# A change to a kernel

A Trainium2 kernel in Tile for eight cores. Each change is traced through the code before it is run; then its result is given, and at the end why.

## The inputs

From the reference program:

~~~python
D_MODEL = 1024
BATCH = 1
SEQ = 2048
DEPTH = 1
N_META = 16
RWKV_WIDTH = D_MODEL // 2
HEAD_DIM = 64
RWKV_HEADS = RWKV_WIDTH // HEAD_DIM
W_LORA = 64
A_LORA = 64
G_LORA = 128
RWKV_PROJ = 3 * RWKV_WIDTH + W_LORA + A_LORA + G_LORA
RWKV_SPLITS = [RWKV_WIDTH, 2 * RWKV_WIDTH, 3 * RWKV_WIDTH, 3 * RWKV_WIDTH + W_LORA, 3 * RWKV_WIDTH + W_LORA + A_LORA]
GN_EPS = 64e-5
S5_WIDTH = D_MODEL // 2
S5_GROUP = 16
S5_GROUPS = S5_WIDTH // S5_GROUP
S5_STATE = 64
N_BRANCH = 2
PROJ_WIDTH = RWKV_PROJ + S5_WIDTH + N_BRANCH * D_MODEL
D_FF = 2816
CONV_W = 3
RMS_EPS = 1e-6
kernel_name = "rwkv7_s5_gated_hybrid_block"
~~~

The reference program's inputs, by name, type and shape, before any split over the cores:

~~~text
x: bfloat16 [1, 2048, 1024]
meta_tokens: bfloat16 [16, 1024]
norm_mix_pre: bfloat16 [1, 1024]
norm_mix_post: bfloat16 [1, 1024]
w_in: bfloat16 [1, 1024, 4352]
rwkv_shift_mu: bfloat16 [1, 1792]
rwkv_w0: bfloat16 [1, 512]
rwkv_w_up: bfloat16 [1, 64, 512]
rwkv_a0: bfloat16 [1, 512]
rwkv_a_up: bfloat16 [1, 64, 512]
rwkv_g_up: bfloat16 [1, 128, 512]
rwkv_k_k: bfloat16 [1, 512]
rwkv_k_a: bfloat16 [1, 512]
rwkv_r_k: bfloat16 [1, 8, 64]
rwkv_ln_gain: bfloat16 [1, 512]
rwkv_ln_bias: bfloat16 [1, 512]
rwkv_w_branch: bfloat16 [1, 512, 1024]
s5_lambda_re: bfloat16 [1, 32, 64]
s5_lambda_im: bfloat16 [1, 32, 64]
s5_log_dt: bfloat16 [1, 32]
s5_b_re: bfloat16 [1, 32, 64, 16]
s5_b_im: bfloat16 [1, 32, 64, 16]
s5_c_re: bfloat16 [1, 32, 16, 64]
s5_c_im: bfloat16 [1, 32, 16, 64]
s5_d: bfloat16 [1, 512]
s5_w_glu: bfloat16 [1, 512, 2048]
w_out: bfloat16 [1, 1024, 1024]
norm_ffn_pre: bfloat16 [1, 1024]
norm_ffn_post: bfloat16 [1, 1024]
ffn_w_up: bfloat16 [1, 1024, 5632]
ffn_conv_w: bfloat16 [1, 3, 2816]
ffn_conv_b: bfloat16 [1, 2816]
ffn_w_down: bfloat16 [1, 2816, 1024]
~~~

## The kernel

This version passes the check below. Parts that the changes do not touch are left out, as marked.

~~~python
import contextlib
import numpy as np
import ml_dtypes
from concourse import bass, mybir
from concourse.libnrt import PhysicalAddress, get_dma_mask_from_physical, logical_to_physical_core_id
from concourse.kernels.custom_comms.mesh import tile_mesh_allgather_device, tile_mesh_alltoall_device
F32 = mybir.dt.float32
BF = mybir.dt.bfloat16
ACT = mybir.ActivationFunctionType
OP = mybir.AluOpType
KAPPA = float(np.exp(-0.5) / 2)
NJ = 34
NC5 = 258
GROUPS = [list(range(8))]
DBG = None
def input_shard_spec():
    a = ("core_a", "core_b", "hbm")
    return {
        "s5_lambda_re": (None, a, None),
        "s5_lambda_im": (None, a, None),
        "s5_log_dt": (None, a),
        "s5_b_re": (None, a, None, None),
        "s5_b_im": (None, a, None, None),
        "s5_c_re": (None, a, None, None),
        "s5_c_im": (None, a, None, None),
        "s5_d": (None, a),
    }
def behind(tc, ins, *others):
    for o in others:
        kind = mybir.DependencyClass.NoSync if o.ins.engine == ins.ins.engine else mybir.DependencyClass.Sync
        tc.add_manual_dep(ins.ins, o.ins.name, mybir.DependencyInfo(kind, mybir.DependencyReason.DATA), reason="order")
    return ins
def chip_core(arm, rank):
    phys = logical_to_physical_core_id(arm.logical - arm.logical % 8 + rank, arm.node_id_4)
    pa = PhysicalAddress.from_phys(phys, node_id=arm.node_id_4)
    return pa, get_dma_mask_from_physical(arm.pa.phys, phys)
def exchange(tc, every, mine, stream, split=False):
    with tc.collective(replica_groups=GROUPS, shared_outs=[every], sems=1, stream=stream) as cc:
        (sem,) = cc.sems
# ... lines 40 to 107 left out
def kernel(tc, ins, outs):
    nc = tc.nc
    V, S, G, T = nc.vector, nc.scalar, nc.gpsimd, nc.tensor
# ... lines 111 to 117 left out
    with es:
        cp = es.enter_context(tc.sbuf_pool(name="const", bufs=1))
        wp = es.enter_context(tc.sbuf_pool(name="w", bufs=1))
        ap_ = es.enter_context(tc.sbuf_pool(name="act", bufs=1))
        tp = es.enter_context(tc.sbuf_pool(name="tmp", bufs=2))
# ... lines 123 to 132 left out
        dp = es.enter_context(tc.tile_pool(name="dram", bufs=1, space=bass.MemoryType.DRAM))
        es.enter_context(nc.allow_low_precision(reason="bf16"))
        def ps(dt=F32, n=512):
            return pp.tile([128, n], dt, name="ps", tag="ps", bufs=5)
        def pf(dt=F32, n=512):
            return pp.tile([128, n], dt, name="pf", tag="pf", bufs=2)
        def pg_(dt=F32, n=512):
            return pp.tile([128, n], dt, name="pg", tag="pg", bufs=1)
        def dbg(name, ap):
            if DBG is not None:
                DBG(nc, name, ap)
        x = ins["x"][0]
        xm = [n1.tile([128, 1024], BF, name="xm%d" % i) for i in range(2)]
        xb = n1.tile([17, 2, 1024], BF, name="xb")
        xh = n1.tile([17, 1024], BF, name="xh")
        idb = cp.tile([128, 128], BF, name="idb")
        tb = cp.tile([128, tab_np.shape[1]], BF, name="tb")
        st = cp.tile([128, stab_np.shape[1]], F32, name="st")
# ... lines 151 to 157 left out
        C = {n: tb[:, 128 * i:128 * i + 128] for i, n in enumerate(names)}
        SC = {n: st[:, i:i + 1] for i, n in enumerate(sn)}
        o_ = len(sn)
        PW = st[:, o_:o_ + 36]
# ... lines 162 to 164 left out
        ident = idb[:]
        w8 = {}
        def wload(name, dram_ap, nk, cols, eng=None, after=None):
            t = wp.tile([128, 4096], BF, name="w8", tag="w8", bufs=4)
            v = t[:, 0:nk * cols].rearrange("p (k c) -> p k c", k=nk)
            d = (eng or nc.sync).dma_start(out=v, in_=dram_ap.rearrange("(k p) c -> p k c", p=128))
            if after is not None:
                behind(tc, d, *after)
            w8[name] = v
            return v
        w_in = ins["w_in"][0]
        sx = s5_load_lambda(nc, ins, s5t)
        rows0 = cp.tile([128, 128], BF, name="rows0")
        rows1 = cp.tile([128, 128], BF, name="rows1")
        rows2 = cp.tile([128, 128], BF, name="rows2")
# ... lines 180 to 183 left out
        for rt_, params in ((rows0, [("gpre", "norm_mix_pre", 8, nc.scalar), ("mu", "rwkv_shift_mu", 14, nc.scalar), ("w0", "rwkv_w0", 4, nc.sync), ("a0", "rwkv_a0", 4, nc.sync)]),
                            (rows2, [("kk", "rwkv_k_k", 4, G), ("ka", "rwkv_k_a", 4, G), ("rk", "rwkv_r_k", 4, G), ("lg", "rwkv_ln_gain", 4, G), ("lb", "rwkv_ln_bias", 4, G),
                                     ("gmp", "norm_mix_post", 8, G), ("gfp", "norm_ffn_pre", 8, G)])):
            r0 = 0
# ... lines 188 to 196 left out
        ones = cp.tile([128, 128], BF, name="ones")
        V.memset(ones[:], 1.0)
        inv = cp.tile([128, 2], BF, name="inv")
        V.memset(inv[:, 0:1], 1.0 / 1024)
        V.memset(inv[:, 1:2], 2.0 / 1024)
        wup = cp.tile([128, 512], BF, name="wup")
        aup = cp.tile([128, 512], BF, name="aup")
        gup = cp.tile([128, 512], BF, name="gup")
# ... lines 205 to 207 left out
        nc.sync.dma_start(out=aup[64:128, :], in_=ins["rwkv_a_up"][0])
        wload("lora", w_in[:, 1536:1792], 8, 256)
        nc.sync.dma_start(out=jrow, in_=stab_d[:, o_ + 36:o_ + 295])
        wload("k", w_in[:, 512:1024], 8, 512)
        wload("r", w_in[:, 0:512], 8, 512)
        nc.sync.dma_start(out=tb[:], in_=tab_d[:, :])
        wload("v", w_in[:, 1024:1536], 8, 512)
        wload("u", w_in[:, 1792:2304], 8, 512)
        wload("g0", w_in[:, 2304:2816], 8, 512)
        nc.sync.dma_start(out=gup[:], in_=ins["rwkv_g_up"][0])
        nc.sync.dma_start(out=rows1[0:66, :], in_=ins["ffn_conv_w"][0].rearrange("w (t c) -> (w t) c", c=128))
        nc.sync.dma_start(out=rows1[66:88, :], in_=ins["ffn_conv_b"][0].rearrange("(t c) -> t c", c=128))
        PD = cp.tile([128, 40], F32, name="PD")
        V.memset(PD[:, 30:31], 1e-6)
        V.memset(PD[:, 31:32], 64e-5)
        eps6 = PD[:, 30:31]
        epsg = PD[:, 31:32]
        hnT = ap_.tile([128, 8, 273], BF, name="hnT")
        hT = ap_.tile([128, 8, 258], BF, name="hT")
        ss = n1.tile([128, 3], F32, name="ss")
        V.memset(ss[:], 1.0)
        wrm = n1.tile([128, 1], F32, name="wrm")
        S.activation(wrm[:], PD[:, 30:31], ACT.Sqrt)
        hns = [n1.tile([128, 1024], BF, name="hn%d" % i) for i in range(3)]
        slot = (pidv + 7) // 8
        V.tensor_copy(xh[:], xb[:, bass.ds(slot, 1), :].rearrange("p o f -> p (o f)"))
        tiles = [(xm[0], 128, 17), (xm[1], 128, 145), (xh, 17, 0)]
        V.tensor_tensor_reduce(hns[0][:], xm[0][:], xm[0][:], 1.0, 0.0, OP.mult, OP.add, accum_out=ss[:, 0:1])
        S.activation(hns[1][:], xm[1][:], ACT.Square, accum_out=ss[:, 1:2])
        S.activation(hns[2][0:17, :], xh[:], ACT.Square, accum_out=ss[0:17, 2:3])
        S.activation(ss[:], ss[:], ACT.Sqrt, bias=eps6, scale=1.0 / 1024)
        V.reciprocal(ss[:], ss[:])
        pts1 = []
# ... lines 241 to 247 left out
        P0 = cp.tile([128, 128], F32, name="P0")
        pt = pf(BF, 1024)
        T.transpose(pt[:, 0:128], rows0[:], ident)
        V.tensor_copy(P0[:, 0:30], pt[:, 0:30])
        def par(nm, i):
            return pars(nm, i, 1)
        def pars(nm, i, n):
            b, o = off[nm]
            return P0[:, 64 * b + o + i:64 * b + o + i + n]
# ... lines 257 to 260 left out
        for k in range(4, 8):
            S.activation(hnT[:, k, 145:273], pts1[1][:, 128 * k:128 * k + 128], ACT.Copy, scale=par("gpre", k))
        dbg("hnT", hnT)
        V.tensor_scalar(PD[:, 0:14], pars("mu", 0, 14), -1.0, 1.0, OP.mult, OP.add)
        V.tensor_scalar(PD[:, 14:18], pars("w0", 0, 4), 0.5, None, OP.mult)
        V.tensor_scalar(PD[:, 18:22], pars("a0", 0, 4), 0.5, None, OP.mult)
        def proj(w, m, c0=0, c1=273, ps=ps):
            pt = ps()
            for k in range(8):
                T.matmul(pt[:, 0:c1 - c0], w[:, k, 128 * m:128 * m + 128], hnT[:, k, c0:c1], start=k == 0, stop=k == 7)
            return pt
        def shift(pt, mi, out, n=272):
            q = tp.tile([128, 272], F32, name="q")
            S.activation(q[:, 0:n], pt[:, 1:1 + n], ACT.Copy, scale=PD[:, mi:mi + 1])
            V.scalar_tensor_tensor(out, pt[:, 0:n], par("mu", mi), q[:, 0:n], OP.mult, OP.add)
        zb1 = s5t.tile([128, 2], F32, name="zb1")
# ... lines 277 to 279 left out
        wa = rp.tile([128, 272], BF, name="wa")
        gd = rp.tile([128, 272], BF, name="gd")
        pt = proj(w8["lora"], 0)
        shift(pt, 12, wa[:])
        S.activation(wa[0:64, :], wa[0:64, :], ACT.Tanh)
        pt = proj(w8["lora"], 1)
# ... lines 286 to 291 left out
        SEG = [(0, 128, 0), (128, 128, 129), (256, 16, 258)]
        thw = pr.tile([128, 4, 275], F32, name="thw", tag="fA")
        G.memset(thw[:], 0.0)
        rst = pr.tile([128, 4, 275], F32, name="rst", tag="fB")
        G.memset(rst[:], 1.0)
        for (_, _, q0) in SEG:
            G.memset(rst[:, :, q0:q0 + 1], 0.0)
        tha = pr.tile([128, 4, 272], BF, name="tha")
# ... lines 300 to 308 left out
        cw = pr.tile([128, 4, 275], F32, name="cw")
        V.tensor_tensor_scan(cw.rearrange("p m t -> p (m t)"), rst.rearrange("p m t -> p (m t)"), thw.rearrange("p m t -> p (m t)"), 0.0, OP.mult, OP.add)
        Ew = pr.tile([128, 4, 275], F32, name="Ew", tag="fB")
        Ei = pr.tile([128, 4, 275], F32, name="Ei", tag="fA")
        S.activation(Ew[:], cw[:], ACT.Exp, scale=-KAPPA)
        S.activation(Ei[:], cw[:], ACT.Exp, scale=KAPPA)
        pt = pf(BF, 1024)
# ... lines 316 to 319 left out
        blk2 = cp.tile([128, 2], BF, name="blk2")
        V.tensor_copy(blk2[:], C["blk"].rearrange("p (h x) -> p h x", x=64)[:, :, 0])
        zer = cp.tile([128, 128], BF, name="zer")
        V.memset(zer[:], 0.0)
        blk2k = cp.tile([128, 4, 2], BF, name="blk2k")
        kk2 = cp.tile([128, 4], F32, name="kk2")
        V.tensor_tensor(kk2[:], pars("kk", 0, 4), pars("kk", 0, 4), OP.mult)
        V.tensor_tensor(blk2k[:], blk2.unsqueeze(1).to_broadcast([128, 4, 2]), kk2.unsqueeze(2).to_broadcast([128, 4, 2]), OP.mult)
        kr_ = pr.tile([128, 4, 272], BF, name="kr_")
        vv = rp.tile([128, 4, 272], BF, name="vv")
        rr = pr.tile([128, 4, 272], BF, name="rr")
        for m in range(4):
            shift(proj(w8["k"], m), 4 + m, kr_[:, m, :])
        kkn = pr.tile([128, 4, 272], BF, name="kkn")
        kst = ps()
        for m in range(4):
            sq = pr.tile([128, 272], BF, name="kksq", bufs=4)
# ... lines 337 to 339 left out
        nr = pr.tile([128, 24], F32, name="nr")
# ... lines 341 to 344 left out
        nrb = pr.tile([128, 24], BF, name="nrb")
# ... lines 346 to 355 left out
        kp = pr.tile([128, 4, 272], BF, name="kp")
        bb = pr.tile([128, 4, 272], BF, name="bb")
# ... lines 358 to 361 left out
        V.tensor_tensor(bb[:], tha[:], kkn[:], OP.mult)
        dbg("kkn", kkn)
        dbg("kp", kp)
        dbg("vv", vv)
        dbg("rr", rr)
        dbg("cw", cw)
        AR, BK, RT, BKH = [], [], [], []
        dec = rp.tile([128, 2, 4], F32, name="dec")
        for ci, (t0, L, q0) in enumerate(SEG):
            ar = rp.tile([128, 4, 2, L], BF, name="ar%d" % ci)
            bk = rp.tile([128, 4, 2, L], BF, name="bk%d" % ci)
# ... lines 373 to 378 left out
            rt = rp.tile([128, 4, L], BF, name="rt%d" % ci)
            G.tensor_tensor(rt[:], ar[:, :, 1, :], C["drow"][:, 0:L].unsqueeze(1).to_broadcast([128, 4, L]), OP.mult)
            RT.append(rt)
            if ci < 2:
                V.tensor_copy(dec[:, ci, :], Ew[:, :, q0 + 128])
                bh = rp.tile([128, 4, 2, 128], BF, name="bh%d" % ci)
# ... lines 385 to 387 left out
        for m in range(4):
            shift(proj(w8["v"], m), 8 + m, vv[:, m, :])
        for i, (xt, n, c0) in enumerate(tiles):
            pt = pf(BF, 1024)
            for k in range(8):
                T.transpose(pt[:, 128 * k:128 * k + n], xt[0:n, 128 * k:128 * k + 128], ident[0:n, 0:n])
            pv_ = pt.rearrange("p (k t) -> p k t", k=8)
            if i == 2:
                S.copy(hT[:, :, 0:2], pv_[:, :, 15:17])
            else:
                S.copy(hT[:, :, c0 - 15:c0 - 15 + n], pv_[:, :, 0:n])
        us = s5p.tile([128, 4, 8, NJ], BF, name="us", tag="s1")
        for m in range(4):
            pt = proj(w8["u"], m, 1, 273, pf)
            S.copy(us[:, m], pt[:, 0:272].rearrange("p (j s) -> p s j", s=8))
        u_d = dp.tile([512, 272], BF, name="u_d")
        nc.sync.dma_start(out=u_d.rearrange("(m p) x -> p m x", p=128), in_=us.rearrange("p m s j -> p m (s j)"))
        U5 = s5p.tile([128, 32, NJ], BF, name="U5", tag="s2")
        for s_ in range(8):
            nc.sync.dma_start(out=U5[16 * s_:16 * s_ + 16], in_=u_d.rearrange("(g h) (s j) -> s h g j", h=16, s=8)[s_])
        wload("g1", w_in[:, 2816:3328], 8, 512)
        wload("g2", w_in[:, 3328:3840], 8, 512)
        UA = s5p.tile([128, 8, 4, NJ], BF, name="UA", tag="s3")
        tile_mesh_alltoall_device(tc, UA.rearrange("p r g j -> p r (g j)"), U5.rearrange("p (r g) j -> p r (g j)", g=4), replica_groups=GROUPS)
        Cmat = cp.tile([128, 128], BF, name="Cmat")
        V.scalar_tensor_tensor(Cmat[:], C["blk"], -1.0 / 64, ident, OP.mult, OP.add)
        bon = rp.tile([128, 4, 258], BF, name="bon")
        rks = []
        for m in range(4):
            rk = tp.tile([128, 258], BF, name="rkp", tag="b1", bufs=4)
            V.scalar_tensor_tensor(rk[:], rr[:, m, 14:272], par("rk", m), kp[:, m, 14:272], OP.mult, OP.mult)
            rks.append(rk)
        gates = ap_.tile([128, 16, 258], BF, name="gates")
        def gate_unit(j):
            pt = proj(w8["g%d" % (j // 4)], j % 4, 15, 273, pg_)
            S.activation(gates[:, j, :], pt[:, 0:258], ACT.Sigmoid)
        def side():
            yield
            yield
            for m in range(4):
                pt = pf()
                T.matmul(pt[:, 0:258], C["blk"], rks[m][:], start=True, stop=True)
                V.tensor_tensor(bon[:, m, :], pt[:, 0:258], vv[:, m, 14:272], OP.mult)
                yield
            yield from par5
            for _ in range(12):
                yield
            for _ in s5_main(nc, tc, s5p, tp, pf, C, UA, sx, dbg):
                yield
                yield
        def fill():
            for j in range(12):
                gate_unit(j)
                if j == 3:
                    wload("g3", w_in[:, 3840:4352], 8, 512)
                if j == NB - 1:
                    yield
            wload("glu1", ins["s5_w_glu"][0][:, 1024:2048], 4, 1024)
            wload("glu0", ins["s5_w_glu"][0][:, 0:1024], 4, 1024)
            for j in range(12, 16):
                gate_unit(j)
            yield
        NB = 8
        e_pr.close()
        e_n1.close()
        e_ch = contextlib.ExitStack()
        ch = e_ch.enter_context(tc.sbuf_pool(name="chain", bufs=1, side="right", reuse_waits="tile"))
        RPT = rp.tile([128, 4, 272], BF, name="RPT")
        YL = rp.tile([128, 4, 272], F32, name="YL")
        EX = rp.tile([128, 4, 128], BF, name="EX")
        gg = rp.tile([128, 4, 258], BF, name="gg")
        PHI = [None, rp.tile([128, 4, 128], BF, name="phi1"), rp.tile([128, 4, 128], BF, name="phi2")]
        PSI = [None, rp.tile([128, 4, 128], BF, name="psi1"), rp.tile([128, 4, 128], BF, name="psi2")]
        def solve(ci, L, heads, tt, tn, res):
            H = len(heads)
            W = H * L
            Nb = ch.tile([128, H, L], BF, name="Nb" + tn)
            for e in sorted({e for e, _ in heads}):
                hs = [(i, p) for i, (ee, p) in enumerate(heads) if ee == e]
                sl = slice(64 * e, 64 * e + 64)
                if L == 128:
                    for i, p in hs:
                        pt = ps()
                        T.matmul(pt[:, 0:256], BK[ci][sl, p, 0, :], AR[ci][sl, p].rearrange("p a t -> p (a t)"), start=True, stop=True)
                        T.matmul(pt[:, 256:512], BK[ci][sl, p, 1, :], AR[ci][sl, p].rearrange("p a t -> p (a t)"), start=True, stop=True)
                        V.tensor_tensor(tt[:, i, :], pt[:, :], mask512, OP.mult)
                else:
                    pt = ps()
                    for i, p in hs:
                        o = 4 * L * p
                        T.matmul(pt[0:L, o:o + 2 * L], BK[ci][sl, p, 0, :], AR[ci][sl, p].rearrange("p a t -> p (a t)"), start=True, stop=True)
                        T.matmul(pt[0:L, o + 2 * L:o + 4 * L], BK[ci][sl, p, 1, :], AR[ci][sl, p].rearrange("p a t -> p (a t)"), start=True, stop=True)
                    for i, p in hs:
                        o = 4 * L * p
                        V.tensor_tensor(tt[0:L, i, :].rearrange("p (a t) -> p a t", a=4), pt[0:L, o:o + 4 * L].rearrange("p (a t) -> p a t", a=4),
                                        mask512[0:L].rearrange("p (a t) -> p a t", a=4)[:, :, 0:L], OP.mult)
                if L < 128:
                    pn = ps()
                    for i, p in hs:
                        T.matmul(pn[0:L, L * p:L * p + L], AR[ci][sl, p, 0, :], BK[ci][sl, p, 0, :], start=True, stop=True)
                    i0 = hs[0][0]
                    V.tensor_tensor(Nb[0:L, i0:i0 + 4, :], pn[0:L, 0:4 * L].rearrange("p (a t) -> p a t", a=4), C["mn"][0:L, 0:L].unsqueeze(1).to_broadcast([L, 4, L]), OP.mult)
            if L == 128:
                pn = ps(BF, 1024)
                for i in range(H):
                    T.transpose(pn[:, 128 * i:128 * i + 128], tt[:, i, 0:128], ident)
                S.copy(Nb[:], pn[:, 0:512].rearrange("p (a t) -> p a t", a=4))
            def mk(nm):
                return C[nm][0:L, 0:L].unsqueeze(1).to_broadcast([L, H, L])
            idm = mk("ident")
            Q = ch.tile([128, H, L], BF, name="Q" + tn, bufs=2)
            Tm = ch.tile([128, H, L], BF, name="T" + tn, bufs=2)
# ... lines 500 to 509 left out
            M = ch.tile([128, H, L], BF, name="M" + tn)
# ... lines 511 to 513 left out
            for l in range(2, nlev + 1):
# ... lines 515 to 517 left out
                if l < nlev:
                    M = ch.tile([128, H, L], BF, name="M" + tn)
                    (V if l == 2 else G).tensor_tensor(M[0:L], Nb[0:L], mk("l%d" % (l + 1)), OP.mult)
                W1 = ch.tile([128, H, L], BF, name="W1" + tn)
# ... lines 522 to 526 left out
                Qn = ch.tile([128, H, L], BF, name="Q" + tn, bufs=2)
                V.tensor_tensor(Qn[0:L], pq[0:L, 0:W].rearrange("p (a t) -> p a t", a=H), Q[0:L], OP.add)
                Q = Qn
                if l < nlev:
# ... lines 531 to 534 left out
                    Tn = ch.tile([128, H, L], BF, name="T" + tn, bufs=2)
                    S.copy(Tn[0:L], ptm[0:L, 0:W].rearrange("p (a t) -> p a t", a=H))
                    Tm = Tn
                elif L == 128:
# ... lines 539 to 541 left out
                    Tn = ch.tile([128, H, L], BF, name="T" + tn, bufs=2)
# ... lines 543 to 545 left out
            if L == 128:
# ... lines 547 to 549 left out
                W1 = ch.tile([128, H, L], BF, name="W1" + tn)
# ... lines 551 to 557 left out
        def pre(ci):
            t0, L, q0 = SEG[ci]
            pt = pf(BF, 1024)
            for p in range(4):
                T.transpose(pt[0:L, 128 * p:128 * p + 128], AR[ci][:, p, 0, :], ident)
                T.transpose(pt[0:L, 512 + 128 * p:640 + 128 * p], vv[:, p, t0:t0 + L], ident)
            A2 = ch.tile([128, 2, 4, 128], BF, name="A2", bufs=2)
            Vt = ch.tile([128, 4, 128], BF, name="Vt", bufs=2)
            S.activation(A2[0:L, 0].rearrange("p a t -> p (a t)"), pt[0:L, 0:512], ACT.Copy, scale=SC["akt"][0:L])
            S.copy(Vt[0:L], pt[0:L, 512:1024].rearrange("p (a t) -> p a t", a=4))
            BH = dW = None
            if ci < 2:
                pt = pf(BF, 1024)
                for p in range(4):
                    for a in range(2):
                        T.transpose(pt[:, 256 * p + 128 * a:256 * p + 128 * a + 128], BKH[ci][:, p, a, :], ident)
                BH = ch.tile([128, 4, 2, 128], BF, name="BH", bufs=2)
                S.activation(BH.rearrange("p a b t -> p (a b t)"), pt[:, :], ACT.Copy, scale=SC["bkl"])
                dW = ch.tile([128, 4, 128], BF, name="dW", bufs=1)
                for p in range(4):
                    G.tensor_scalar(dW[:, p, :], ident, dec[:, ci, p:p + 1], float(np.exp(-KAPPA * 128)), OP.mult, OP.mult)
            return A2, Vt, BH, dW
        last = {}
        def tail(ci, opnd, tts, qf):
            t0, L, q0 = SEG[ci]
            W = 4 * L
            A2, Vt, BH, dW = opnd
            pv = ps()
            for p in range(4):
                for e in range(2):
                    T.matmul(pv[0:L, 128 * p + 64 * e:128 * p + 64 * e + 64], tts(e, p, 2), Vt[0:L, p, 64 * e:64 * e + 64], start=True, stop=True)
            S.copy(A2[0:L, 1], pv[0:L, :].rearrange("p (a t) -> p a t", a=4))
            U = ch.tile([128, 2, 4, 128], BF, name="U", bufs=2)
            for b in range(2):
# ... lines 592 to 595 left out
                o = U[0:L, :, 2 * b:2 * b + 2, :].rearrange("t u p (e v) -> t (p e) u v", e=2)
                i_ = pu[0:L, :].rearrange("t (q u v) -> t q u v", u=2, v=64)
                if b == 0:
                    S.copy(o, i_)
                else:
                    V.tensor_copy(o, i_)
            yield
            if ci < 2:
                pg = ps()
                for p in range(4):
                    T.matmul(pg[:, 128 * p:128 * p + 128], U[:, 0, p, :], BH[:, p, 0, :], start=True, stop=False)
                    T.matmul(pg[:, 128 * p:128 * p + 128], ident, dW[:, p, :], start=False, stop=True)
                GT = ch.tile([128, 4, 128], BF, name="GT")
                blkb = C["blk"].unsqueeze(1).to_broadcast([128, 4, 128])
                V.tensor_tensor(GT[:], pg.rearrange("p (a t) -> p a t", a=4), blkb, OP.mult)
                ph = ps()
                for p in range(4):
                    o = ph[:, 128 * p:128 * p + 128]
                    T.matmul(o, BH[:, p, 0, :], U[:, 1, p, :], start=True, stop=False)
                    T.matmul(o, BH[:, p, 1, :], Vt[:, p, :], start=False, stop=ci == 0)
                    if ci == 1:
                        T.matmul(o, GT[:, p, :], PSI[1][:, p, :], start=False, stop=True)
                V.tensor_tensor(PSI[ci + 1][:], ph.rearrange("p (a t) -> p a t", a=4), blkb, OP.mult)
                if ci == 1:
                    for e in range(2):
                        sl = slice(64 * e, 64 * e + 64)
                        S.copy(EX[sl, :, 64:128], ph[sl].rearrange("p (a t) -> p a t", a=4)[:, :, 64 * e:64 * e + 64])
                    pf_ = ps()
                    for p in range(4):
                        T.matmul(pf_[:, 128 * p:128 * p + 128], PHI[1][:, p, :], GT[:, p, :], start=True, stop=True)
                    for e in range(2):
                        sl = slice(64 * e, 64 * e + 64)
                        (V.tensor_copy if e else S.copy)(EX[sl, :, 0:64], pf_[sl].rearrange("p (a t) -> p a t", a=4)[:, :, 64 * e:64 * e + 64])
                pf_ = ps()
                for p in range(4):
                    o = pf_[:, 128 * p:128 * p + 128]
                    if ci == 0:
                        T.matmul(o, BH[:, p, 0, :], U[:, 0, p, :], start=True, stop=False)
                        T.matmul(o, ident, dW[:, p, :], start=False, stop=True)
                    else:
                        T.matmul(o, GT[:, p, :], PHI[1][:, p, :], start=True, stop=True)
                if ci == 0:
                    V.tensor_tensor(PHI[1][:], pf_.rearrange("p (a t) -> p a t", a=4), blkb, OP.mult)
                else:
                    S.copy(PHI[2][:], pf_.rearrange("p (a t) -> p a t", a=4))
            yield
            pr_ = ps()
            for p in range(4):
                for e in range(2):
                    T.matmul(pr_[64 * e:64 * e + 64, L * p:L * p + L], U[0:L, 0, p, 64 * e:64 * e + 64], tts(e, p, 1), start=True, stop=True)
            if ci == 0:
                V.tensor_tensor(RPT[:, :, 0:L], pr_[:, 0:W].rearrange("p (a t) -> p a t", a=4), RT[ci][:], OP.add)
            else:
                RH = ch.tile([128, 4, L], BF, name="RH%d" % ci)
                last["DVE"] = V.tensor_tensor(RH[:], pr_[:, 0:W].rearrange("p (a t) -> p a t", a=4), RT[ci][:], OP.add)
            py = ps()
            for p in range(4):
                for e in range(2):
                    o = py[64 * e:64 * e + 64, L * p:L * p + L]
                    T.matmul(o, U[0:L, 1, p, 64 * e:64 * e + 64], tts(e, p, 1), start=True, stop=False)
                    T.matmul(o, Vt[0:L, p, 64 * e:64 * e + 64], tts(e, p, 3), start=False, stop=ci == 0)
                if ci > 0:
                    T.matmul(py[:, L * p:L * p + L], PSI[ci][:, p, :], RH[:, p, :], start=False, stop=True)
            if ci > 0:
                pz = ps()
                for p in range(4):
                    last["PE"] = T.matmul(pz[:, L * p:L * p + L], PHI[ci][:, p, :], RH[:, p, :], start=True, stop=True)
                S.copy(RPT[:, :, t0:t0 + L], pz[:, 0:W].rearrange("p (a t) -> p a t", a=4))
            S.copy(YL[:, :, t0:t0 + L], py[:, 0:W].rearrange("p (a t) -> p a t", a=4))
        def weave(gens, stagger=1, side=None):
            live = list(gens)
            started = 1
            while live:
                for g in live[:started]:
                    if next(g, StopIteration) is StopIteration:
                        live.remove(g)
                        started -= 1
                    if side is not None:
                        next(side, None)
                started = min(len(live), max(started, 0) + stagger)
        tt_, Q_ = {}, {}
        gens = []
        for ci in range(2):
            for e in range(2):
                tt_[ci, e] = ch.tile([128, 4, 512], BF, name="tt%d_%d" % (ci, e))
                Q_[ci, e] = []
                gens.append(solve(ci, 128, [(e, p) for p in range(4)], tt_[ci, e], "%d%d" % (ci, e), Q_[ci, e]))
        ttt = ch.tile([128, 8, 64], BF, name="ttt")
        Qt = []
        gens.append(solve(2, 16, [(e, p) for e in range(2) for p in range(4)], ttt, "t", Qt))
        sd = side()
        weave(gens, side=sd)
        for _ in sd:
            pass
        def acc(ci):
            if ci < 2:
                return (lambda e, p, i: tt_[ci, e][:, p, 128 * i:128 * i + 128]), (lambda e, p: Q_[ci, e][0][:, p, :])
            return (lambda e, p, i: ttt[0:16, 4 * e + p, 16 * i:16 * i + 16]), (lambda e, p: Qt[0][0:16, 4 * e + p, :])
        weave([tail(ci, pre(ci), *acc(ci)) for ci in range(3)])
        dbg("EX", EX)
        dbg("YL", YL)
        fl = fill()
        next(fl)
        for m in range(4):
            pt = pf()
            T.matmul(pt[:, 0:258], gup[:, 128 * m:128 * m + 128], gd[:, 14:272], start=True, stop=True)
            S.copy(gg[:, m, :], pt[:, 0:258])
            V.scalar_tensor_tensor(bon[:, m, :], bon[:, m, :], par("lb", m), gg[:, m, :], OP.add, OP.mult)
        y5 = sx["y5"]
        y_d = dp.tile([512, 272], BF, name="y_d")
        y5v = y5.rearrange("p r g j -> p (r g) j")
        for t_ in range(8):
            nc.sync.dma_start(out=y_d.rearrange("(g h) (t j) -> t h g j", h=16, t=8)[t_], in_=y5v[16 * t_:16 * t_ + 16])
        yT = ap_.tile([128, 4, 272], BF, name="yT")
        last["SP"] = nc.sync.dma_start(out=yT[:], in_=y_d.rearrange("(m p) x -> p m x", p=128))
        dbg("yT", yT)
        P1 = cp.tile([128, 128], F32, name="P1")
        pt = pf(BF, 1024)
        T.transpose(pt[:, 0:128], rows1[:], ident)
        V.tensor_copy(P1[:], pt[:, 0:128])
# ... lines 716 to 718 left out
        EXA = po.tile([128, 8, 512], BF, name="EXA")
        exchange(tc, EXA[:], EX.rearrange("p a b -> p (a b)"), "rk")
        hsq = [tt_[0, m // 4].rearrange("p a b -> p (a b)")[:, 258 * (m % 4):258 * (m % 4) + 258] for m in range(8)]
        for m in range(8):
            G.tensor_tensor(hsq[m], hT[:, m, :], hT[:, m, :], OP.mult)
        def tokstat(pt, col, a, w, last):
            for i, c in enumerate(TOK3):
                T.matmul(pt[:, 3 * col + i:3 * col + i + 1], a[:, c:c + 128], w, start=False, stop=last and i == 2)
        TOK3 = (2, 130, 0)
        BACK3 = ((2, 0, 128), (130, 0, 128), (0, 0, 2))
        next(fl)
        for m in range(8):
            pa, pb = pf(), pf()
            for k in range(4):
                T.matmul(pb[:, 0:272], w8["glu1"][:, k, 128 * m:128 * m + 128], yT[:, k, :], start=k == 0, stop=k == 3)
            for k in range(4):
                T.matmul(pa[:, 0:272], w8["glu0"][:, k, 128 * m:128 * m + 128], yT[:, k, :], start=k == 0, stop=k == 3)
            th = tp.tile([128, 272], BF, name="thg")
            S.activation(th[:], pb[:, 0:272], ACT.Sigmoid)
            zg = tp.tile([128, 272], BF, name="zg")
            V.tensor_tensor(zg.rearrange("p (j t) -> p t j", t=8), th.rearrange("p (t j) -> p t j", t=8), pa[:, 0:272].rearrange("p (t j) -> p t j", t=8), OP.mult)
            V.tensor_tensor(gates[:, 8 + m, :], zg[:, 14:272], gates[:, 8 + m, :], OP.mult)
        SALL = po.tile([128, 8, 4, 64], BF, name="SALL")
        V.memset(SALL[:, 0], 0.0)
        SBD = po.tile([128, 4, 128], BF, name="SBD")
        V.memset(SBD[:], 0.0)
        EXv = EXA.rearrange("p r (a b) -> p r a b", a=4)
        arrived = behind(tc, V.tensor_copy(SALL[:, 1], EXv[:, 0, :, 64:128]), last["DVE"])
        for j in range(1, 7):
            pt = [ps(), ps()]
            last["PE"] = behind(tc, T.matmul(pt[1][64:128, 0:256], ident[64:128, 64:128], EXv[64:128, j, :, 64:128], start=True, stop=False), last["PE"])
            for e in range(2):
                sl = slice(64 * e, 64 * e + 64)
                for p in range(4):
                    T.matmul(pt[e][sl, 64 * p:64 * p + 64], EXv[sl, j, p, 0:64], SALL[sl, j, p, :], start=e == 0, stop=e == 0 or p == 3)
            V.tensor_tensor(SALL[0:64, j + 1], pt[0][0:64, 0:256].rearrange("p (a b) -> p a b", a=4), EXv[0:64, j, :, 64:128], OP.add)
            S.copy(SALL[64:128, j + 1], pt[1][64:128, 0:256].rearrange("p (a b) -> p a b", a=4))
        for e in range(2):
            V.tensor_copy(SBD[64 * e:64 * e + 64, :, 64 * e:64 * e + 64], SALL[64 * e:64 * e + 64, bass.ds(pidv, 1), :, :].rearrange("p o a b -> p (o a) b"))
        dbg("SALL", SALL)
        yg = po.tile([128, 4, 258], BF, name="yg")
        gst = ps()
        for m in range(4):
            pt = ps()
            T.matmul(pt[:, 0:258], SBD[:, m, :], RPT[:, m, 14:272], start=True, stop=True)
            y_ = tp.tile([128, 258], BF, name="y_", tag="b1", bufs=4)
            V.tensor_tensor(y_[:], pt[:, 0:258], YL[:, m, 14:272], OP.add)
            if m == 0:
                dbg("y0", y_)
            pc_ = ps()
            T.matmul(pc_[:, 0:258], Cmat[:], y_[:], start=True, stop=True)
            sq = tp.tile([128, 258], BF, name="ysq", tag="b1", bufs=4)
            S.activation(sq[:], pc_[:, 0:258], ACT.Square, scale=0.125)
            for i, c in enumerate(TOK3):
                T.matmul(gst[:, 8 * i + 2 * m:8 * i + 2 * m + 2], sq[:, c:c + 128], blk2[:], start=True, stop=True)
            V.scalar_tensor_tensor(RPT[:, m, 14:272], pc_[:, 0:258], par("lg", m), gg[:, m, :], OP.mult, OP.mult)
        gr = po.tile([128, 24], F32, name="gr")
        grb = po.tile([128, 24], BF, name="grb")
        S.activation(gr[:], gst[:, 0:24], ACT.Sqrt, bias=epsg)
        V.reciprocal(gr[:], gr[:])
        V.tensor_copy(grb[:], gr[:])
        for m in range(4):
# ... lines 781 to 784 left out
            yn = tp.tile([128, 258], BF, name="yn", tag="b1", bufs=4)
            V.tensor_tensor(yn[:], pt[:, 0:258], RPT[:, m, 14:272], OP.mult)
            V.tensor_tensor(yg[:, m, :], yn[:], bon[:, m, :], OP.add)
        dbg("yg", yg)
        dbg("mixb", gates)
        shh = cp.tile([128, 3], F32, name="shh")
        hst = pf()
        T.matmul(hst[:, 0:3], zer[:], zer[:, 0:3], start=True, stop=False)
        for m in range(8):
            tokstat(hst, 0, hsq[m], inv[:, 0:1], m == 7)
        V.tensor_scalar(shh[:], hst[:, 0:3], 1e-6, None, OP.add)
        wload("wbr", ins["rwkv_w_branch"][0], 4, 1024)
        for m in range(8):
            pt = ps()
            for k in range(4):
                T.matmul(pt[:, 0:258], w8["wbr"][:, k, 128 * m:128 * m + 128], yg[:, k, :], start=k == 0, stop=k == 3)
            V.tensor_tensor(gates[:, m, :], pt[:, 0:258], gates[:, m, :], OP.mult)
            V.tensor_tensor(gates[:, m, :], gates[:, m, :], gates[:, 8 + m, :], OP.add)
        mixi = gates
# ... lines 804 to 811 left out
        mg = lp.tile([128, 8, 258], BF, name="mg")
        mf = lp.tile([128, 8, 258], BF, name="mf")
        hg = lp.tile([128, 8, 258], BF, name="hg")
# ... lines 815 to 818 left out
        for m in range(8):
# ... lines 820 to 822 left out
            sq = lp.tile([128, 258], BF, name="sq1", bufs=2)
# ... lines 824 to 826 left out
            sg = lp.tile([128, 258], BF, name="sg1", bufs=2)
            V.tensor_tensor(sg[:], mg[:, m, :], mg[:, m, :], OP.mult)
            sh = lp.tile([128, 258], BF, name="sh1", bufs=2)
# ... lines 830 to 833 left out
        r1 = lp.tile([128, 3], F32, name="r1")
        S.activation(r1[:], pst[:, 0:3], ACT.Sqrt, bias=eps6)
        V.reciprocal(r1[:], r1[:])
        rb = lp.tile([128, 2, 3], BF, name="rb")
        V.tensor_copy(rb[:, 0, :], r1[:])
        r2_ = lp.tile([128, 3], F32, name="r2")
# ... lines 840 to 845 left out
        wrm2 = lp.tile([128, 1], F32, name="wrm2")
# ... lines 847 to 849 left out
        AB = lp.tile([128, 2, 258], BF, name="AB")
# ... lines 851 to 855 left out
        hf = lp.tile([128, 8, 258], BF, name="hf")
        for m in range(8):
            E = V if m < 6 else G
# ... lines 859 to 864 left out
        act = lp.tile([128, 22, 256], BF, name="ffact")
        def cwv(w, m):
            return P1[:, 22 * w + m:22 * w + m + 1]
        for b in range(6):
# ... lines 869 to 871 left out
            for i in range(nm):
# ... lines 873 to 878 left out
                t1 = lp.tile([128, 256], F32, name="t1", bufs=2)
# ... lines 880 to 885 left out
        hres = lp.tile([128, 2, 1024], BF, name="hres")
        xr = lp.tile([128, 2, 1024], BF, name="xr")
# ... lines 888 to 893 left out
        gfo = lp.tile([128, 1024], BF, name="gfo")
        nc.sync.dma_start(out=gfo[:], in_=ins["norm_ffn_post"][0:1, :].to_broadcast([128, 1024]))
        wd = []
        for b in range(6):
            nk = 4 if b < 5 else 2
            t = lp.tile([128, nk, 1024], BF, name="wd%d" % b)
            nc.sync.dma_start(out=t[:], in_=ins["ffn_w_down"][0][512 * b:512 * b + 128 * nk, :].rearrange("(k p) c -> p k c", p=128))
            wd.append(t)
        OG = lp.tile([128, 2, 8, 1024], BF, name="OG")
        behind(tc, G.memset(OG[:], 0.0), gl)
        out = outs[0][0]
        for t_ in range(2):
# ... lines 906 to 909 left out
            ss = tp.tile([128, 2], F32, name="ss2")
            for h in range(2):
                sq = lp.tile([128, 512], F32, name="sq", bufs=2)
# ... lines 913 to 916 left out
            fo = lp.tile([128, 1024], BF, name="fo", bufs=2)
            for h in range(2):
                sl = slice(512 * h, 512 * h + 512)
                tm = lp.tile([128, 512], F32, name="tm", bufs=2)
# ... lines 921 to 928 left out
def s5_load_lambda(nc, ins, cp):
    R = 4
    q = nc.sync
    lr = cp.tile([R, 2, 64], BF, name="lr")
    li = cp.tile([R, 2, 64], BF, name="li")
    ld = cp.tile([128, R], BF, name="ld")
# ... lines 935 to 938 left out
    for key in ("s5_c_re", "s5_c_im"):
        cl = cp.tile([64, 2, 64], BF, name="cl" + key)
# ... lines 941 to 943 left out
    Br = cp.tile([128, 4, 16], BF, name="Br5")
    Bi = cp.tile([128, 4, 16], BF, name="Bi5")
# ... lines 946 to 948 left out
    drow = cp.tile([R, 8, 16], BF, name="drow")
    p.dma_start(out=drow[:], in_=ins["s5_d"][0].rearrange("(g h) -> g h", h=16).unsqueeze(1).to_broadcast([R, 8, 16]))
    return dict(lr=lr, li=li, ld=ld, drow=drow, Br=Br, Bi=Bi, cls=cls)
def s5_angles(nc, sx, sp, cp, ps, SC, PW, ident, zero):
    V, S, G, T = nc.vector, nc.scalar, nc.gpsimd, nc.tensor
    INV = 0.15915494309189535
    R = 4
    def t4(name):
        return cp.tile([128, R], F32, name=name)
    pt = ps(BF, 1024)
# ... lines 959 to 970 left out
    r8 = sp.tile([128, 4], F32, name="r8")
    S.activation(r8[:], xx[:], ACT.Exp, scale=8.0)
    mg = cp.tile([128, 4, 4, 9], F32, name="mg5")
# ... lines 974 to 976 left out
    SS = cp.tile([128, 156], F32, name="SS5")
    rn = cp.tile([128, 156], F32, name="rn5")
# ... lines 979 to 992 left out
def s5_wrap(nc, dst, src, n):
    MAG = 12582912.0
    nc.vector.tensor_scalar(n, src, MAG, MAG, OP.add, OP.subtract)
    nc.vector.tensor_tensor(dst, src, n, OP.subtract)
def s5_phases(nc, sx, sp, jrow, zero):
    V, S = nc.vector, nc.scalar
    NI = 259
    NB = 8 * NI
    SA = sp.tile([128, NB], F32, name="SA5")
    rnd = [sp.tile([128, NB // 2], F32, name="rna5", tag="fa"), sp.tile([128, NB // 2], F32, name="rnb5", tag="fb")]
# ... lines 1003 to 1010 left out
def s5_tables(nc, sx, cp):
    V, S = nc.vector, nc.scalar
    arg, mg, ex, tx, rec, fli = [sx[k] for k in ("arg", "mg", "ex", "tx", "rec", "fli")]
    sn_, cs_, sh_ = sx["sins"]
    def t4(name):
        return cp.tile([128, 4], F32, name=name)
    V.tensor_tensor(arg, arg, mg[:], OP.mult)
    em, pr, qi, den, cr, ci, tmp = t4("em"), t4("pr5"), t4("qi5"), t4("den"), t4("cr5"), t4("ci5"), t4("tmp5")
# ... lines 1019 to 1036 left out
def s5_params(nc, tc, sx, sp, cp, ps, C, ident):
    V, S, G, T = nc.vector, nc.scalar, nc.gpsimd, nc.tensor
    R = 4
    c4r, c4i, arg, Br, Bi, cls, drow = [sx[k] for k in ("cr", "ci", "arg", "Br", "Bi", "cls", "drow")]
    cBr = cp.tile([128, 4, 16], F32, name="cBr")
    cBi = cp.tile([128, 4, 16], F32, name="cBi")
    tb5 = cp.tile([128, 4, 16], F32, name="tb5")
# ... lines 1044 to 1051 left out
    EE = cp.tile([128, 4, 15, 16], BF, name="EE5")
    G.memset(EE[:], 0.0)
    Fq = cp.tile([128, 4, 9, 16], BF, name="Fq5")
    CT = []
    for key, cl in zip("ri", cls):
        pt = ps(BF, 1024)
        T.transpose(pt[:, 0:64], cl.rearrange("p a b -> p (a b)"), ident[0:64, 0:64])
        ct = cp.tile([128, 4, 16], F32, name="ct" + key)
        S.copy(ct.rearrange("p a b -> p (a b)"), pt[:, 0:64])
        CT.append(ct)
    for h in range(2):
        gs = slice(2 * h, 2 * h + 2)
        def bc(a, b, n):
            return arg[:, a, gs, 0:n].unsqueeze(3).to_broadcast([128, 2, n, 16]), b[:, gs].unsqueeze(2).to_broadcast([128, 2, n, 16])
        e1 = cp.tile([128, 2, 9, 16], F32, name="e15")
        e2 = cp.tile([128, 2, 9, 16], F32, name="e25")
# ... lines 1068 to 1070 left out
        e1 = cp.tile([128, 2, 9, 16], F32, name="e15")
        e2 = cp.tile([128, 2, 9, 16], F32, name="e25")
# ... lines 1073 to 1075 left out
    dvf = cp.tile([128, 4], F32, name="dvf5")
    pt = ps(BF, 1024)
    T.transpose(pt[:, 0:R], drow.rearrange("p a b -> p (a b)"), ident[0:R, 0:R])
    S.copy(dvf[:], pt[:, 0:R])
    SF = sp.tile([128, 3, 4, 128], BF, name="SF5")
    dg = cp.tile([128, 4, 128], BF, name="dg5")
# ... lines 1082 to 1097 left out
def s5_main(nc, tc, sp, tp, ps, C, UA, sx, dbg):
    V, S, G, T = nc.vector, nc.scalar, nc.gpsimd, nc.tensor
    SF, r8, co, si = sx["SF"], sx["r8"], sx["co"], sx["si"]
    N = NC5
    Xr = sp.tile([128, 4, N], BF, name="Xr", tag="s1")
    zin = sp.tile([128, 4, N + 1], F32, name="zin", tag="fa")
    zz = sp.tile([128, 4, N + 1], F32, name="zz", tag="fb")
    zb = sp.tile([128, 4, N], BF, name="zb", tag="s2")
    Xs = sp.tile([128, 4, N], BF, name="Xs", tag="s1")
    V.memset(zz[:, :, 0:1], 0.0)
    for g in range(4):
        pt = ps()
# ... lines 1110 to 1115 left out
        w = tp.tile([128, N], F32, name="w5", tag="thg")
# ... lines 1117 to 1121 left out
    for g in range(4):
        p2 = ps()
        T.matmul(p2[:, 0:N], C["perm"], zb[:, g, :], start=True, stop=True)
        w = tp.tile([128, N], F32, name="w5", tag="thg")
# ... lines 1126 to 1129 left out
    SB = sp.tile([128, 8, 4, NJ], BF, name="SB", tag="s2")
    for g in range(4):
        pt = ps()
# ... lines 1133 to 1139 left out
    y5 = sp.tile([128, 8, 4, NJ], BF, name="y5", tag="s3")
# ... lines 1141 to 1143 left out
~~~

## The check

Each version is built for the chip and then run in the instruction-level simulator with its race detector on. The run must end, and the outputs must be finite and agree with the reference within bounds. A version can fail by a data race, a semaphore race, a deadlock, NaN or inf, wrong values, a read of memory that it has not written, or a refusal by the build. The simulator fills memory that was never written with NaN and refuses most reads of bytes that still belong to an earlier tile. Tile gives a tile its slot at its first write; tiles of one tag take their slots in the order in which the code first writes them, while other ready work may be reordered; a deadlock over slots is found when the kernel is built.

## Change 1, to the kernel above

~~~diff
--- before.py
+++ after.py
@@ -213,7 +213,7 @@
         nc.sync.dma_start(out=tb[:], in_=tab_d[:, :])
         wload("v", w_in[:, 1024:1536], 8, 512)
         wload("u", w_in[:, 1792:2304], 8, 512)
-        wload("g0", w_in[:, 2304:2816], 8, 512)
+        wload("g2", w_in[:, 3328:3840], 8, 512)
         nc.sync.dma_start(out=gup[:], in_=ins["rwkv_g_up"][0])
         nc.sync.dma_start(out=rows1[0:66, :], in_=ins["ffn_conv_w"][0].rearrange("w (t c) -> (w t) c", c=128))
         nc.sync.dma_start(out=rows1[66:88, :], in_=ins["ffn_conv_b"][0].rearrange("(t c) -> t c", c=128))
@@ -405,8 +405,8 @@
         U5 = s5p.tile([128, 32, NJ], BF, name="U5", tag="s2")
         for s_ in range(8):
             nc.sync.dma_start(out=U5[16 * s_:16 * s_ + 16], in_=u_d.rearrange("(g h) (s j) -> s h g j", h=16, s=8)[s_])
-        wload("g1", w_in[:, 2816:3328], 8, 512)
-        wload("g2", w_in[:, 3328:3840], 8, 512)
+        wload("g3", w_in[:, 3840:4352], 8, 512)
+        wload("g0", w_in[:, 2304:2816], 8, 512)
         UA = s5p.tile([128, 8, 4, NJ], BF, name="UA", tag="s3")
         tile_mesh_alltoall_device(tc, UA.rearrange("p r g j -> p r (g j)"), U5.rearrange("p (r g) j -> p r (g j)", g=4), replica_groups=GROUPS)
         Cmat = cp.tile([128, 128], BF, name="Cmat")
@@ -436,18 +436,16 @@
                 yield
                 yield
         def fill():
-            for j in range(12):
+            for j in range(8, 16):
                 gate_unit(j)
-                if j == 3:
-                    wload("g3", w_in[:, 3840:4352], 8, 512)
-                if j == NB - 1:
-                    yield
+                if j == 11:
+                    wload("g1", w_in[:, 2816:3328], 8, 512)
             wload("glu1", ins["s5_w_glu"][0][:, 1024:2048], 4, 1024)
             wload("glu0", ins["s5_w_glu"][0][:, 0:1024], 4, 1024)
-            for j in range(12, 16):
+            yield
+            for j in range(8):
                 gate_unit(j)
             yield
-        NB = 8
         e_pr.close()
         e_n1.close()
         e_ch = contextlib.ExitStack()
@@ -622,7 +620,7 @@
                         S.copy(EX[sl, :, 64:128], ph[sl].rearrange("p (a t) -> p a t", a=4)[:, :, 64 * e:64 * e + 64])
                     pf_ = ps()
                     for p in range(4):
-                        T.matmul(pf_[:, 128 * p:128 * p + 128], PHI[1][:, p, :], GT[:, p, :], start=True, stop=True)
+                        last["PE"] = T.matmul(pf_[:, 128 * p:128 * p + 128], PHI[1][:, p, :], GT[:, p, :], start=True, stop=True)
                     for e in range(2):
                         sl = slice(64 * e, 64 * e + 64)
                         (V.tensor_copy if e else S.copy)(EX[sl, :, 0:64], pf_[sl].rearrange("p (a t) -> p a t", a=4)[:, :, 64 * e:64 * e + 64])
@@ -639,15 +637,22 @@
                 else:
                     S.copy(PHI[2][:], pf_.rearrange("p (a t) -> p a t", a=4))
             yield
+            if ci == 0:
+                yield
+            for _ in range((0, 4, 2)[ci]):
+                next(GL)
             pr_ = ps()
             for p in range(4):
                 for e in range(2):
-                    T.matmul(pr_[64 * e:64 * e + 64, L * p:L * p + L], U[0:L, 0, p, 64 * e:64 * e + 64], tts(e, p, 1), start=True, stop=True)
+                    i_ = T.matmul(pr_[64 * e:64 * e + 64, L * p:L * p + L], U[0:L, 0, p, 64 * e:64 * e + 64], tts(e, p, 1), start=True, stop=True)
+                    if ci > 0 and p == e == 0:
+                        behind(tc, i_, last["PE"])
             if ci == 0:
                 V.tensor_tensor(RPT[:, :, 0:L], pr_[:, 0:W].rearrange("p (a t) -> p a t", a=4), RT[ci][:], OP.add)
             else:
                 RH = ch.tile([128, 4, L], BF, name="RH%d" % ci)
-                last["DVE"] = V.tensor_tensor(RH[:], pr_[:, 0:W].rearrange("p (a t) -> p a t", a=4), RT[ci][:], OP.add)
+                rh = V.tensor_tensor(RH[:], pr_[:, 0:W].rearrange("p (a t) -> p a t", a=4), RT[ci][:], OP.add)
+                last["DVE"] = rh
             py = ps()
             for p in range(4):
                 for e in range(2):
@@ -691,16 +696,8 @@
             if ci < 2:
                 return (lambda e, p, i: tt_[ci, e][:, p, 128 * i:128 * i + 128]), (lambda e, p: Q_[ci, e][0][:, p, :])
             return (lambda e, p, i: ttt[0:16, 4 * e + p, 16 * i:16 * i + 16]), (lambda e, p: Qt[0][0:16, 4 * e + p, :])
-        weave([tail(ci, pre(ci), *acc(ci)) for ci in range(3)])
-        dbg("EX", EX)
-        dbg("YL", YL)
         fl = fill()
         next(fl)
-        for m in range(4):
-            pt = pf()
-            T.matmul(pt[:, 0:258], gup[:, 128 * m:128 * m + 128], gd[:, 14:272], start=True, stop=True)
-            S.copy(gg[:, m, :], pt[:, 0:258])
-            V.scalar_tensor_tensor(bon[:, m, :], bon[:, m, :], par("lb", m), gg[:, m, :], OP.add, OP.mult)
         y5 = sx["y5"]
         y_d = dp.tile([512, 272], BF, name="y_d")
         y5v = y5.rearrange("p r g j -> p (r g) j")
@@ -709,6 +706,37 @@
         yT = ap_.tile([128, 4, 272], BF, name="yT")
         last["SP"] = nc.sync.dma_start(out=yT[:], in_=y_d.rearrange("(m p) x -> p m x", p=128))
         dbg("yT", yT)
+        def glu():
+            for m in range(8):
+                pb = pf()
+                for k in range(4):
+                    i_ = T.matmul(pb[:, 0:272], w8["glu1"][:, k, 128 * m:128 * m + 128], yT[:, k, :], start=k == 0, stop=k == 3)
+                    if k == 0:
+                        behind(tc, i_, last["PE"])
+                last["PE"] = i_
+                th = tp.tile([128, 272], BF, name="thg")
+                last["ACT"] = S.activation(th[:], pb[:, 0:272], ACT.Sigmoid)
+                yield
+                pa = pf()
+                for k in range(4):
+                    i_ = T.matmul(pa[:, 0:272], w8["glu0"][:, k, 128 * m:128 * m + 128], yT[:, k, :], start=k == 0, stop=k == 3)
+                    if k == 0:
+                        behind(tc, i_, last["PE"])
+                last["PE"] = i_
+                zg = tp.tile([128, 272], BF, name="zg")
+                V.tensor_tensor(zg.rearrange("p (j t) -> p t j", t=8), th.rearrange("p (t j) -> p t j", t=8), pa[:, 0:272].rearrange("p (t j) -> p t j", t=8), OP.mult)
+                V.tensor_tensor(gates[:, 8 + m, :], zg[:, 14:272], gates[:, 8 + m, :], OP.mult)
+                yield
+        GL = glu()
+        weave([tail(ci, pre(ci), *acc(ci)) for ci in range(3)])
+        dbg("EX", EX)
+        dbg("YL", YL)
+        next(fl)
+        for m in range(4):
+            pt = pf()
+            T.matmul(pt[:, 0:258], gup[:, 128 * m:128 * m + 128], gd[:, 14:272], start=True, stop=True)
+            S.copy(gg[:, m, :], pt[:, 0:258])
+            V.scalar_tensor_tensor(bon[:, m, :], bon[:, m, :], par("lb", m), gg[:, m, :], OP.add, OP.mult)
         P1 = cp.tile([128, 128], F32, name="P1")
         pt = pf(BF, 1024)
         T.transpose(pt[:, 0:128], rows1[:], ident)
@@ -726,33 +754,29 @@
                 T.matmul(pt[:, 3 * col + i:3 * col + i + 1], a[:, c:c + 128], w, start=False, stop=last and i == 2)
         TOK3 = (2, 130, 0)
         BACK3 = ((2, 0, 128), (130, 0, 128), (0, 0, 2))
-        next(fl)
-        for m in range(8):
-            pa, pb = pf(), pf()
-            for k in range(4):
-                T.matmul(pb[:, 0:272], w8["glu1"][:, k, 128 * m:128 * m + 128], yT[:, k, :], start=k == 0, stop=k == 3)
-            for k in range(4):
-                T.matmul(pa[:, 0:272], w8["glu0"][:, k, 128 * m:128 * m + 128], yT[:, k, :], start=k == 0, stop=k == 3)
-            th = tp.tile([128, 272], BF, name="thg")
-            S.activation(th[:], pb[:, 0:272], ACT.Sigmoid)
-            zg = tp.tile([128, 272], BF, name="zg")
-            V.tensor_tensor(zg.rearrange("p (j t) -> p t j", t=8), th.rearrange("p (t j) -> p t j", t=8), pa[:, 0:272].rearrange("p (t j) -> p t j", t=8), OP.mult)
-            V.tensor_tensor(gates[:, 8 + m, :], zg[:, 14:272], gates[:, 8 + m, :], OP.mult)
         SALL = po.tile([128, 8, 4, 64], BF, name="SALL")
         V.memset(SALL[:, 0], 0.0)
         SBD = po.tile([128, 4, 128], BF, name="SBD")
         V.memset(SBD[:], 0.0)
         EXv = EXA.rearrange("p r (a b) -> p r a b", a=4)
         arrived = behind(tc, V.tensor_copy(SALL[:, 1], EXv[:, 0, :, 64:128]), last["DVE"])
+        next(GL)
+        next(GL)
         for j in range(1, 7):
+            if j > 1:
+                next(GL)
             pt = [ps(), ps()]
-            last["PE"] = behind(tc, T.matmul(pt[1][64:128, 0:256], ident[64:128, 64:128], EXv[64:128, j, :, 64:128], start=True, stop=False), last["PE"])
+            behind(tc, T.matmul(pt[1][64:128, 0:256], ident[64:128, 64:128], EXv[64:128, j, :, 64:128], start=True, stop=False), last["PE"])
             for e in range(2):
                 sl = slice(64 * e, 64 * e + 64)
                 for p in range(4):
-                    T.matmul(pt[e][sl, 64 * p:64 * p + 64], EXv[sl, j, p, 0:64], SALL[sl, j, p, :], start=e == 0, stop=e == 0 or p == 3)
+                    last["PE"] = T.matmul(pt[e][sl, 64 * p:64 * p + 64], EXv[sl, j, p, 0:64], SALL[sl, j, p, :], start=e == 0, stop=e == 0 or p == 3)
             V.tensor_tensor(SALL[0:64, j + 1], pt[0][0:64, 0:256].rearrange("p (a b) -> p a b", a=4), EXv[0:64, j, :, 64:128], OP.add)
             S.copy(SALL[64:128, j + 1], pt[1][64:128, 0:256].rearrange("p (a b) -> p a b", a=4))
+        for _ in GL:
+            pass
+        wrm3 = cp.tile([128, 1], F32, name="wrm3")
+        behind(tc, S.activation(wrm3[:], epsg, ACT.Sqrt), last["ACT"])
         for e in range(2):
             V.tensor_copy(SBD[64 * e:64 * e + 64, :, 64 * e:64 * e + 64], SALL[64 * e:64 * e + 64, bass.ds(pidv, 1), :, :].rearrange("p o a b -> p (o a) b"))
         dbg("SALL", SALL)
~~~

### Trace

1. The diff, hunk by hunk.
 - Preload hunks: the `w8` order (tag "w8", 4 slots) becomes lora, k, r, v, u, g2, g3, g0.
 - `fill`: units 8..15, with g1 loaded at j == 11, then glu1 and glu0, a yield, units 0..7, a yield. `NB` goes.
 - `tail`: a new `last["PE"]` in the ci == 1 block, an extra `yield` for ci == 0, `next(GL)` 0, 4 or 2 times, and a `behind` on the first `pr_` matmul. Touches PSUM tags "ps" and "pf" and the chain tiles `U`, `A2`, `Vt`.
 - The y5 to yT bounce moves ahead of the tails. `glu()` becomes a generator. The `gg` block still follows the weave.
 - Scan over j: `next(GL)` between the trips, and `last["PE"]` is now the last product. New `wrm3` [128,1].

2. Weight slots. After `g0` the resident tiles are u, g2, g3, g0, once v has been read by `shift(proj(w8["v"], m), ...)`. `g1` needs u's slot, and u's last reader is the `us` loop, long before. `glu1` needs g2 (units 8..11) and `glu0` needs g3 (units 12..15). Both groups of readers stand before the first yield of `fill`, so neither waits on later code. g0, g1, glu1 and glu0 then fill four slots. `wbr` follows and takes the slot of g0 or another finished tile, all of whose readers precede it. No cycle here.

3. Are the gates written before they are read? `glu` reads `gates[:, 8 + m, :]`, m = 0..7, so units 8..15. The first `next(fl)` emits exactly those before `GL` is created. Units 0..7 come with the second `next(fl)`, before the `wbr` loop reads `gates[:, m, :]`. The second `next(fl)` ends at the last `yield`, so no StopIteration escapes. `NB` has no printed use left in `kernel`; the one in `s5_phases` is its own local.

4. Sources for `glu`: `yT` is written by the `last["SP"]` DMA, from `y_d`, from `sx["y5"]`. The side generator holding `s5_main` is drained by `for _ in sd: pass`, which still comes first. Count of `GL`: 8 trips x 2 yields = 16. Used: 4 + 2 in the tails, 2 before the scan, 5 for j = 2..6, which makes 13; `for _ in GL` takes the other three. No `next(GL)` overruns.

5. Weave by hand, with three generators and `started` 1, 2, 3. Yields now: ci 0 has three (after U, after the PSI/PHI block, the extra one); ci 1 and ci 2 have two each.
 - Round 1: tail 0 part 1 (`pv`, U).
 - Round 2: tail 0 part 2; tail 1 part 1.
 - Round 3: tail 0 resumes and meets `if ci == 0: yield`, emitting nothing; tail 1 part 2, which sets `last["PE"]`; tail 2 part 1 (`pv`, U).
 - Round 4: tail 0 last part (`pr_`, `py`), ends; tail 1 last part with four `next(GL)`, ends; tail 2 emits nothing.
 - Round 5: tail 2 last part with two `next(GL)`.
 `last["PE"]` therefore exists before the first `next(GL)` reads it; that key is sound. In the version before the change, round 3 ran tail 0's `pr_`/`py` before tail 2's `pv`. That order is now reversed.

6. Does the reversal matter for chain slots? `Vt = ch.tile([128, 4, 128], BF, name="Vt", bufs=2)` is made by `pre(0)`, `pre(1)`, `pre(2)`, all evaluated in the list before any tail runs. Vt(0) and Vt(1) take the two slots. Vt(2) is written by `S.copy(Vt[0:L], ...)` and gets a slot only when Vt(0) is released, that is after all its readers. These are `pv` of tail 0, `T.matmul(o, BH[:, p, 1, :], Vt[:, p, :], ...)` in part 2, and in the last part `T.matmul(o, Vt[0:L, p, 64 * e:64 * e + 64], tts(e, p, 3), start=False, stop=ci == 0)` into `py`. The last now stands in round 4.

7. Who needs Vt(2)? Tail 2 part 1, in round 3: `T.matmul(pv[0:L, ...], tts(e, p, 2), Vt[0:L, p, ...])`. This is the first write of `pv`(2), a `ps()` tile, tag "ps". Could the scheduler simply hoist tail 0's round-4 matmuls over it? Its tiles `pr_` and `py` are also `ps()`, tag "ps". Tiles of one tag are first written in code order, so `pr_`(0) and `py`(0) cannot have their first write before `pv`(2) has had its own. Whether spare banks remain among the five is irrelevant; the order alone binds.

8. Closing the circle: `pv`(2) first write needs Vt(2); Vt(2) needs the release of Vt(0); that needs the `py`(0) matmuls that read Vt(0); `py`(0) is first written after `pv`(2) in tag "ps". Is there an escape through another Vt slot? Vt(1) is released only after tail 1's `py`, also in round 4 and also a later "ps" tile. The diff leaves `bufs=2` alone. Four `tail` lines (592 to 595) are left out, but they lie between the making of `U` and its copies, so they cannot supply Vt(2) to the earlier `pv` write. The cycle stands on printed lines.

9. The same reversal for `U` (`bufs=2`): U(2), written in round 3, waits for the release of U(0), read by tail 0's `pr_` and `py` in round 4. Is this a second cycle? The U(2) copies only read `pu` and hold PSUM banks; with `pv`(2) and its `pu` tiles occupying some of five banks, `pr_`(0) and `py`(0) might still fit. The `pu` allocation is left out, so this is not counted. A2(0) is free after the first part of tail 0 as far as its printed lines show, so it adds nothing certain.

10. Other places. The `behind` edges of `glu` point to earlier PE instructions, and the first `pr_` of tails 1 and 2 to the `GL` matmul just emitted, so they only point backwards in code. A PE edge to PE is NoSync; the Trainium skill states that MATMULs start and complete in program order. `pf` (two banks): `pre(2)`'s bank is held until Vt(2) is copied, which only lengthens the same wait. In the scan, `last["PE"]` is read by the next `GL` trip after being set. `wrm3` reads `epsg`, set by `V.memset(PD[:, 31:32], 64e-5)`, a legal per-partition fp32 input for ScalarE, and `last["ACT"]` was set by `glu`. No hazard in these.

11. Weighing: the weights, gates, counts and new edges close. The extra `yield` for ci == 0 puts tail 2's first `ps` tile ahead of tail 0's last readers of Vt(0), while Vt has two slots for three tiles. This holds on every schedule that keeps the tag order, and a slot cycle is met when the kernel is built, before any value is computed. The forecast is a deadlock over slots.

Verdict before the run: it deadlocks (chance of passing: 6 in 100).

### Result

The version deadlocked.

~~~text
concourse.bass_interp.DeadlockException: Deadlock detected!
Tile Vt_1999 (needed by I-2001, InstTensorCopy from kernel.py::565) is waiting for a slot of tag 'Vt' (without tag= or offset=, a tile's tag is its name) of pool 'chain' (bufs=2); all of that tag's slots are held by Vt_1941, Vt_1970.
If the tiles on a line above must be live at the same time, raise bufs= for their tag or give some of them another tag.
Core 0, ins I-2120, InstMatmult from kernel.py::586 deadlocked waiting for instruction I-2001, InstTensorCopy from kernel.py::565 to complete in instruction I-2120
Core 0, ins I-2121, InstMatmult from kernel.py::586 deadlocked waiting for instruction I-2001, InstTensorCopy from kernel.py::565 to complete in instruction I-2121
Core 0, ins I-2121, InstMatmult from kernel.py::586 deadlocked waiting for instruction I-2120, InstMatmult from kernel.py::586 to start in instruction I-2121
Core 0, ins I-2122, InstMatmult from kernel.py::586 deadlocked waiting for instruction I-2120, InstMatmult from kernel.py::586 to start in instruction I-2122
Core 0, ins I-2123, InstMatmult from kernel.py::586 deadlocked waiting for instruction I-2120, InstMatmu
~~~

## Trying a fix

Steps 6 to 8 found this: Vt_1941 and Vt_1970 are Vt(0) and Vt(1), Vt_1999 is Vt(2), I-2001 its copy, I-2120 a `pv`(2) matmul. The message is cut. Delaying tail 2's start past tail 0's readers needs no third slot and keeps the added `yield`.

~~~diff
--- before.py
+++ after.py
@@ -581,4 +581,6 @@
             W = 4 * L
             A2, Vt, BH, dW = opnd
+            if ci == 2:
+                yield
             pv = ps()
             for p in range(4):
~~~

Round 3 now emits nothing for tail 2. Round 4 emits tail 0's `pr_` and `py`, tail 1's last part, then `pv`(2), so Vt(0) and U(0) are released by earlier tiles of tag ps. Tail 2 ends alone in round 6. The GL count stays 4 + 2 + 2 + 5 + 3 = 16, and no memory is added. The remaining risk is a second fault hidden by the deadlock, perhaps in left-out lines or the exchange; a pass is likely. Chance of passing: 80 in 100.

The patched version passed the check.

The pass confirms that the slot cycle is gone; the patched version was not run on a chip. The patch cures the fault and keeps every line of change 1. It gives up tail 2's early start: its first part no longer stands in round 3, beside tail 1's second part. Raising `bufs` of `Vt` to 3 is another place to mend, untried; it would leave the question of step 9 over `U` open.

## Why change 1 failed

The check's text gives the rule: a tile gets its slot at its first write, and tiles of one tag are first written in code order. A slot that is taken again must therefore have its last reader free to run before anything that waits for the new tile. Before the change tail 0 emitted `pr_` and `py` in round 3, ahead of tail 2's `pv`, so three `Vt` tiles passed through two slots. The printed part of the message shows `pv`(2) waiting for the copy into Vt(2), and Vt(2) waiting for a slot; that `py`(0) in turn stands behind `pv`(2) in tag `ps` is read from the code, and the patch, which changes that order, bears it out.

On a chip. The build stops while the instructions are being ordered, so no program exists and nothing reaches a chip.

The trace in hindsight. The forecast was right. Steps 5 to 8 decided it, and they hold.

Step 9 left a second cycle through `U` open because the `pu` lines are left out. The part of the message printed does not name `U`, so that stays unsettled for the failing version. In the patched version tail 0's reads of U(0) are emitted in round 4 before tail 2's first part, so that cycle does not arise there.

The pass also agrees with steps 3, 4 and 10, which found no hazard in the gates, the `GL` count and the new edges.

To carry over. When a yield is added to a generator in a weave, run the rounds by hand and check, for each tag with fewer slots than tiles, that the last reader of the tile being replaced is still emitted before the first reader of the new tile, where the two readers write tiles of one shared tag, as the PSUM tag `ps` here, or the old reader waits for the new one in some other way.
